# A change to a kernel

A Trainium2 kernel in Tile for eight cores. Each change is traced through the code before it is run; then its result is given, and at the end why.

## The inputs

From the reference program:

~~~python
D_MODEL = 1024
BATCH = 1
SEQ = 512
DEPTH = 2
CHUNK = 64
N_A_LAYERS = DEPTH // 2
N_B_LAYERS = DEPTH - N_A_LAYERS
EPS = 1e-6
SGU_BLOCK = 128
SGU_WIDTH = 2 * D_MODEL
SGU_GROUPS = 8
SGU_GROUP_DIM = SGU_WIDTH // SGU_GROUPS
N_HEADS = 16
HEAD_DIM = D_MODEL // N_HEADS
Q_BLOCK = 128
N_GROUPS = 4
EXPERTS_PER_GROUP = 8
N_EXPERTS = N_GROUPS * EXPERTS_PER_GROUP
TOP_K = 2
D_EXPERT = D_MODEL // 2
EXPERT_BLOCK = 128
kernel_name = "yoco_gmlp_fox_hmoe_trunk"
_drawn_inputs = setup_float32
def setup_float32(seed: int = 0) -> dict:
    key = jax.random.key(0)
    ks = jax.random.split(key, 32)
    def nrm(k, shape, scale):
        return jax.random.normal(k, shape, jnp.float32) * scale
    def gain(k, shape):
        return 1.0 + 0.02 * jax.random.normal(k, shape, jnp.float32)
    NA, NB, L = N_A_LAYERS, N_B_LAYERS, DEPTH
    return {
        "x": nrm(ks[0], (BATCH, SEQ, D_MODEL), 1.0),
        "a_norm": gain(ks[1], (NA, D_MODEL)),
        "a_w_in": nrm(ks[2], (NA, D_MODEL, 2 * SGU_WIDTH), D_MODEL ** -0.5),
        "a_b_in": nrm(ks[3], (NA, 2 * SGU_WIDTH), 0.01),
        "a_v_norm": gain(ks[4], (NA, SGU_WIDTH)),
        "a_w_s": nrm(ks[5], (NA, SGU_GROUPS, SGU_BLOCK, SGU_BLOCK), SGU_BLOCK ** -0.5),
        "a_b_s": gain(ks[6], (NA, SGU_GROUPS, SGU_BLOCK)),
        "a_w_out": nrm(ks[7], (NA, SGU_WIDTH, D_MODEL), SGU_WIDTH ** -0.5),
        "kv_norm": gain(ks[8], (D_MODEL,)),
        "kv_w": nrm(ks[9], (D_MODEL, 2 * D_MODEL + N_HEADS), D_MODEL ** -0.5),
        "kv_b_f": nrm(ks[10], (N_HEADS,), 0.01),
        "k_norm": gain(ks[11], (HEAD_DIM,)),
        "b_norm": gain(ks[12], (NB, D_MODEL)),
        "b_w_qg": nrm(ks[13], (NB, D_MODEL, 2 * D_MODEL), D_MODEL ** -0.5),
        "q_norm": gain(ks[14], (NB, HEAD_DIM)),
        "b_w_out": nrm(ks[15], (NB, D_MODEL, D_MODEL), D_MODEL ** -0.5),
        "m_norm": gain(ks[16], (L, D_MODEL)),
        "m_w_group": nrm(ks[17], (L, D_MODEL, N_GROUPS), D_MODEL ** -0.5),
        "m_b_group": nrm(ks[18], (L, N_GROUPS), 0.01),
        "m_w_expert": nrm(ks[19], (L, D_MODEL, N_EXPERTS), D_MODEL ** -0.5),
        "m_b_expert": nrm(ks[20], (L, N_EXPERTS), 0.01),
        "m_w1": nrm(ks[21], (L, N_EXPERTS, D_MODEL, D_EXPERT), D_MODEL ** -0.5),
        "m_w3": nrm(ks[22], (L, N_EXPERTS, D_MODEL, D_EXPERT), D_MODEL ** -0.5),
        "m_w2": nrm(ks[23], (L, N_EXPERTS, D_EXPERT, D_MODEL), D_EXPERT ** -0.5),
    }
def setup_float32(seed=0):
    import zlib
    import numpy as np
    out = dict(_drawn_inputs(seed))
    spreads = {}
    factors = {'a_b_in': 2.969,
     'kv_norm': 3.213,
     'kv_b_f': 8.0,
     'k_norm': 8.0,
     'b_norm': 4.08,
     'q_norm': 5.244,
     'm_b_group': 3.181,
     'm_b_expert': 3.165}
    for name, (base, spread) in spreads.items():
        noise = np.random.default_rng([zlib.crc32(name.encode()), seed]).standard_normal(out[name].shape)
        drawn = base * np.exp(spread * noise) if base else spread * noise
        out[name] = __import__('jax').numpy.asarray(drawn.astype(out[name].dtype))
    for name, factor in factors.items():
        out[name] = (out[name] * factor).astype(out[name].dtype)
    return out
def setup_inputs():
    return {k: jnp.asarray(v).astype(jnp.bfloat16) for k, v in setup_float32(0).items()}
~~~

## The kernel

This version passes the check below. Parts that the changes do not touch are left out, as marked.

~~~python
import concourse.tile as tile
import concourse.bass as bass
from concourse import mybir
from concourse.masks import make_identity
F32 = mybir.dt.float32
BF = mybir.dt.bfloat16
F16 = mybir.dt.float16
I32 = mybir.dt.int32
U32 = mybir.dt.uint32
ALU = mybir.AluOpType
ACT = mybir.ActivationFunctionType
AX = mybir.AxisListType
RG = [list(range(8))]
C = 80
EPS = 1e-6
def input_shard_spec():
    s = ("core_a", "core_b", "hbm")
    return {
        "m_w1": (None, s, None, None),
        "m_w3": (None, s, None, None),
        "m_w2": (None, s, None, None),
        "a_w_s": (None, s, None, None),
        "a_b_s": (None, s, None),
        "a_v_norm": (None, s),
    }
def kernel(tc, ins, outs):
    nc = tc.nc
    V, S, G, T, SP = nc.vector, nc.scalar, nc.gpsimd, nc.tensor, nc.sync
# ... lines 29 to 32 left out
    with es:
# ... lines 34 to 36 left out
        ps = es.enter_context(tc.psum_pool(name="ps", bufs=8))
        per = es.enter_context(tc.sbuf_pool(name="per", bufs=1))
        def psum(name, dt=F32):
            return ps.tile([128, 2048 // (4 if dt == F32 else 2)], dt, name=name, tag="ps")
        def a2a(dst, src, pattern, kind="rearrange"):
            with tc.collective(replica_groups=RG, shared_outs=[dst], sems=1) as cc:
                (recv,) = cc.sems
                inc = cc.remote_dma_broadcast_einops(dst, src, remote_sem=recv, **{kind: pattern})
                cc.wait_inc(recv, inc, acquire=[dst])
        phA = tc.sbuf_pool(name="phA", bufs=1)
        pa = phA.__enter__()
        x_sb = pa.tile([128, 4, 1024], BF, name="x_sb")
        VR = cst.tile([8, 128], BF, name="VR")
        S.dma_start(out=VR[:], in_=ins["a_norm"][0].rearrange("(a p) -> a p", p=128))
# ... lines 51 to 53 left out
        VL = cst.tile([34, 128], BF, name="VL")
        def rows(eng, t, r0, src, n):
            eng.dma_start(out=t[r0:r0 + n, :], in_=src.rearrange("(a p) -> a p", p=128))
        BR = cst.tile([1, 640], BF, name="BR")
        BL = cst.tile([1, 80], BF, name="BL")
        V.memset(BL[:], -1e30)
        win = pa.tile([128, 8, 512], BF, name="win")
        wi = ins["a_w_in"][0].rearrange("(a p) f -> p a f", p=128)
        SP.dma_start(out=win[:, :, 256:512], in_=wi[:, :, bass.ds(pid * 256 + 2048, 256)])
        VU = cst.tile([2, 128], BF, name="VU")
        SP.dma_start(out=VU[:], in_=ins["a_b_in"][0, bass.ds(pid * 256, 256)].rearrange("(a p) -> a p", p=128))
        SP.dma_start(out=BR[:, 0:256], in_=ins["a_b_in"][0:1, bass.ds(pid * 256 + 2048, 256)])
        S.dma_start(out=BR[:, 256:384], in_=ins["a_b_s"][0, 0:1, :])
        S.dma_start(out=BR[:, 384:640], in_=ins["a_v_norm"][0:1, :])
        SP.dma_start(out=win[:, :, 0:256], in_=wi[:, :, bass.ds(pid * 256, 256)])
        ws_sb = pa.tile([128, 128], BF, name="ws_sb")
        S.dma_start(out=ws_sb[:], in_=ins["a_w_s"][0, 0])
        xo = per.tile([128, 512], BF, name="xo")
        for n in range(2):
            SP.dma_start(out=xo[n * 64:(n + 1) * 64, :], in_=ins["x"][0, bass.ds(pid * 64, 64), n * 512:(n + 1) * 512])
        awo = [pa.tile([128, 8, 1024], BF, name=f"awo{h}") for h in range(2)]
        def load_awo(h):
            SP.dma_start(out=awo[h][:], in_=ins["a_w_out"][0, h * 1024:(h + 1) * 1024, :].rearrange("(a p) f -> p a f", p=128))
        load_awo(0)
        def gate(dst, src):
            G.tensor_copy(dst, src)
        def alloc_expert(l, e, pool):
            return dict(w1=pool.tile([128, 8, 512], BF, name=f"w1_{l}_{e}", tag="w1"),
                        w3=pool.tile([128, 8, 512], BF, name=f"w3_{l}_{e}", tag="w3"),
                        w2=pool.tile([128, 4, 1024], BF, name=f"w2_{l}_{e}", tag="w2"), l=l, e=e)
        def load_w(W, which, src=None, lo=0.0, hi=1.0):
            w = W[which]
            na = w.shape[1]
            aa = slice(int(lo * na), int(hi * na))
            if src is not None:
                gate(w[0:1, aa.start, 0:1], src)
            SP.dma_start(out=w[:, aa], in_=ins["m_" + which][W["l"], W["e"]].rearrange("(a p) f -> p a f", p=128)[:, aa])
        wall = per.tile([128, 8, 528], F16, name="wall")
# ... lines 92 to 96 left out
        def load_attn(wk_raw, wq_raw):
            SP.dma_start(out=wk_raw[:, :, 0:128], in_=kvv[:, :, bass.ds(pid * 128, 128)])
            SP.dma_start(out=wk_raw[:, :, 128:256], in_=kvv[:, :, bass.ds(pid * 128 + 1024, 128)])
            SP.dma_start(out=wk_raw[:, :, 256:272], in_=kvv[:, :, 2048:2064])
            SP.dma_start(out=wq_raw[:, :, 0:128], in_=qgv[:, :, bass.ds(pid * 128, 128)])
            SP.dma_start(out=wq_raw[:, :, 128:256], in_=qgv[:, :, bass.ds(pid * 128 + 1024, 128)])
        idf = cst.tile([128, 128], F32, name="idf")
        ones_f = cst.tile([128, 128], F32, name="ones_f")
        V.memset(ones_f[:], 1.0)
        G.affine_select(out=idf[:], in_=ones_f[:], pattern=[[-1, 128]], compare_op=ALU.is_equal, fill=0.0, base=0, channel_multiplier=1)
        jk = cst.tile([128, 512], BF, name="jk")
        V.memset(jk[:], 0.0)
        idb = cst.tile([128, 128], BF, name="idb")
        idh = cst.tile([128, 128], F16, name="idh")
        V.tensor_copy(idb[:], idf[:])
        V.tensor_copy(idh[:], idf[:])
        dup = cst.tile([64, 128], BF, name="dup")
        for h in range(2):
            V.tensor_copy(dup[:, h * 64:(h + 1) * 64], idf[0:64, 0:64])
        ones_b = cst.tile([128, 128], BF, name="ones_b")
        V.memset(ones_b[:], 1.0)
        hsum = cst.tile([128, 128], F32, name="hsum")
# ... lines 119 to 121 left out
        Lt = cst.tile([64, 128], BF, name="Lt")
        G.affine_select(out=Lt[:], in_=ones_b[0:64, :], pattern=[[0, 2], [1, 64]], compare_op=ALU.is_gt, fill=0.0, base=0, channel_multiplier=-1)
        negm = cst.tile([128, 128], BF, name="negm")
        zer = cst.tile([128, 128], BF, name="zer")
        V.memset(zer[:], 0.0)
        G.affine_select(out=negm[:], in_=zer[:], pattern=[[-1, 128]], compare_op=ALU.is_ge, fill=-1e30, base=0, channel_multiplier=1)
        ioc = cst.tile([128, 128], F16, name="ioc")
        iot = cst.tile([128, 32], F32, name="iot")
        G.iota(ioc[:], pattern=[[1, 128]], base=1, channel_multiplier=0, allow_small_or_imprecise_dtypes=True)
        G.iota(iot[:], pattern=[[1, 32]], base=0, channel_multiplier=0, allow_small_or_imprecise_dtypes=True)
        tri = cst.tile([128, 512], F16, name="tri")
# ... lines 133 to 135 left out
        rowm = cst.tile([128, 1], F32, name="rowm")
        selc = cst.tile([128, 1], F32, name="selc")
        V.scalar_tensor_tensor(out=rowm[:], in0=idf[:, 2:3], scalar=-1.0, in1=idf[:, 3:4], op0=ALU.mult, op1=ALU.subtract)
        V.scalar_tensor_tensor(out=rowm[:], in0=rowm[:], scalar=idf[:, 66:67], in1=idf[:, 67:68], op0=ALU.subtract, op1=ALU.subtract)
        V.scalar_tensor_tensor(out=selc[:], in0=idf[:, 1:2], scalar=idf[:, 3:4], in1=idf[:, 64:65], op0=ALU.add, op1=ALU.add)
        V.tensor_tensor(out=selc[:], in0=selc[:], in1=idf[:, 66:67], op=ALU.add)
        epsc = cst.tile([128, 1], F32, name="epsc")
        V.memset(epsc[:], EPS)
        bd64 = cst.tile([128, 128], BF, name="bd64")
# ... lines 145 to 147 left out
        mhalf = cst.tile([128, 16], F32, name="mhalf")
        V.memset(mhalf[:], -0.5)
        wr_raw = cst.tile([128, 2, 8, 40], BF, name="wr_raw")
        V.memset(wr_raw[:], 0.0)
        fzb = cst.tile([1, 16], BF, name="fzb")
# ... lines 153 to 159 left out
        def load_router(l):
            o = 40 * l
            G.dma_start(out=BL[:, o:o + 4], in_=ins["m_b_group"][l:l + 1, :])
            G.dma_start(out=BL[:, o + 8:o + 40], in_=ins["m_b_expert"][l:l + 1, :])
            G.dma_start(out=wr_raw[:, l, :, 0:4], in_=ins["m_w_group"][l].rearrange("(a p) f -> p a f", p=128))
            G.dma_start(out=wr_raw[:, l, :, 8:40], in_=ins["m_w_expert"][l].rearrange("(a p) f -> p a f", p=128))
# ... lines 166 to 168 left out
        vec = cst.tile([128, 46], F32, name="vec")
        V.tensor_copy(vec[:, 0:8], pv[:, 0:8])
        bcv = pa.tile([128, 512], F32, name="bcv")
        bc = cst.tile([128, 80], F32, name="bc")
        mask3 = cst.tile([128, 3, 4], F32, name="mask3")
# ... lines 174 to 179 left out
        def warm_pe(n):
            pj = psum("pj")
            for _ in range(n):
                T.matmul(pj[:], lhsT=idb[:], rhs=jk[:], start=True, stop=True)
        def rsqrt(dst, src, n, scale):
            V.tensor_scalar(out=dst, in0=src, scalar1=scale, scalar2=EPS, op0=ALU.mult, op1=ALU.add)
            G.tensor_tensor(out=dst, in0=dst, in1=mhalf[:, 0:n], op=ALU.pow)
        sq = pa.tile([128, 1024], BF, name="sq")
        ss = pa.tile([128, 4], F32, name="ss")
        rx = pa.tile([128, 4], F32, name="rx")
        xhi = pa.tile([128, 8, 512], F16, name="xhi")
        xlo = pa.tile([128, 8, 512], F16, name="xlo")
        pz = [psum(f"pz{t}") for t in range(4)]
        def vmm(d):
            for t in range(4):
                for xx in (xhi, xlo):
                    T.matmul(pz[t][:, 0:256], lhsT=xx[:, d, t * 128:(t + 1) * 128], rhs=win[:, d, 256:512],
                             start=d == 0 and xx is xhi, stop=d == 7 and xx is xlo)
# ... lines 198 to 219 left out
        vf = pa.tile([128, 4, 256], F32, name="vf")
        vss = pa.tile([128, 4], F32, name="vss")
# ... lines 222 to 227 left out
        bs4 = pa.tile([1, 4, 128], BF, name="bs4")
# ... lines 229 to 231 left out
        wsT = pa.tile([128, 128], BF, name="wsT")
# ... lines 233 to 235 left out
        for t in range(4):
            dg = pa.tile([128, 128], F32, name="dg", tag="dg", bufs=4)
            V.tensor_scalar(out=dg[:], in0=idf[:], scalar1=rx[:, t:t + 1], scalar2=None, op0=ALU.mult)
            dgs.append(dg)
        vsr = pa.tile([128, 8, 4], F32, name="vsr")
# ... lines 241 to 243 left out
        rv = pa.tile([128, 4], F32, name="rv")
        def rv_chain():
            vst = pa.tile([128, 4], F32, name="vst")
            V.tensor_reduce(out=vst[:], in_=vsr[:].rearrange("p r f -> p f r"), axis=AX.X, op=ALU.add)
            rsqrt(rv[:], vst[:], 4, 1.0 / 2048)
        uT = pa.tile([128, 2, 512], F32, name="uT")
        pu = []
        for j in range(2):
# ... lines 252 to 256 left out
            if j == 0:
# ... lines 258 to 260 left out
                rb = pa.tile([128, 512], F32, name="rb")
# ... lines 262 to 265 left out
        vhi = pa.tile([128, 4, 256], F16, name="vhi")
        vlo = pa.tile([128, 4, 256], F16, name="vlo")
# ... lines 268 to 270 left out
        V.tensor_tensor(out=uT[:, 1, :], in0=pu[1][:], in1=rb[:], op=ALU.mult)
        S.activation(out=uT[:, 1, :], in_=uT[:, 1, :], func=ACT.Gelu_apprx_tanh, bias=vec[:, 9:10])
        grs = []
        for j in range(2):
# ... lines 275 to 279 left out
            gs = pa.tile([128, 8, 2, 64], F16, name=f"gs{j}")
            t1 = pa.tile([128, 8, 64], F32, name="t1", tag="t1", bufs=2)
# ... lines 282 to 284 left out
            gr = pa.tile([128, 8, 2, 64], F16, name=f"gr{j}")
# ... lines 286 to 297 left out
        wr = cst.tile([128, 2, 8, 40], F32, name="wr")
        def fold_router(l):
            pb2 = psum("pb2")
            T.matmul(pb2[:, 0:40], lhsT=ones_b[0:1, :], rhs=BL[:, 40 * l:40 * l + 40], start=True, stop=True)
            V.tensor_copy(bc[:, 40 * l:40 * l + 40], pb2[:, 0:40])
            V.tensor_tensor(out=wr[:, l], in0=wr_raw[:, l], in1=vec[:, 28 + 8 * l:36 + 8 * l].unsqueeze(2).to_broadcast([128, 8, 40]), op=ALU.mult)
        fold_router(0)
        qg8 = cst.tile([128, 1], F32, name="qg8")
        V.tensor_scalar(out=qg8[:], in0=vec[:, 45:46], scalar1=0.125, scalar2=None, op0=ALU.mult)
        x1 = per.tile([128, 512], F32, name="x1")
# ... lines 308 to 316 left out
        V.tensor_tensor(out=x1[:], in0=po[:], in1=xo[:], op=ALU.add)
        phA.__exit__(None, None, None)
        def norm_row(xt, nm, mid=None):
            pbp = per
            s1 = pbp.tile([128, 1], F32, name="s1" + nm, tag="s1", bufs=2)
            j1 = pbp.tile([128, 512], F32, name="j1" + nm, tag="j1", bufs=1)
            S.activation(out=j1[:], in_=xt[:], func=ACT.Square, accum_out=s1[:])
            if mid:
                mid()
            p1 = psum("p1")
            T.matmul(p1[:, 0:1], lhsT=hsum[:], rhs=s1[:], start=True, stop=True)
            r1 = pbp.tile([128, 1], F32, name="r1" + nm, tag="r1", bufs=2)
            rsqrt(r1[:], p1[:, 0:1], 1, 1.0 / 1024)
            return r1
        raws = []
        def moe(l, xin, W, plan_h, plan_w, after):
            phM = tc.sbuf_pool(name=f"phM{l}", bufs=1)
            pbp = phM.__enter__()
            W = W + [alloc_expert(l, 3, pbp)]
            if l == 0:
                raws.append(pbp.tile([128, 8, 272], BF, name="wk_raw"))
                raws.append(pbp.tile([128, 8, 256], BF, name="wq_raw"))
# ... lines 339 to 344 left out
            xT = pbp.tile([128, 8, 64], F32, name="xT" + nm, tag="xT")
            def mid():
                V.tensor_copy(xT[:, 4:8].rearrange("p a q -> p (a q)"), px[:, 256:512])
                S.copy(xT[:, 0:4].rearrange("p a q -> p (a q)"), px[:, 0:256])
            r1 = norm_row(xin, nm, mid)
            S.preload_act_table_set("exp_and_others")
            hn = pbp.tile([128, 512], F16, name="hn" + nm, tag="hn")
            V.tensor_scalar(out=hn[:], in0=xin[:], scalar1=r1[:], scalar2=None, op0=ALU.mult)
            H = pbp.tile([128, 8, 512], F16, name="H" + nm, tag="H")
            P = pbp.tile([128, 8, 384], F16, name="P" + nm, tag="P")
            acc = pbp.tile([128, 8, 512], F16, name="acc" + nm, tag="acc")
            hids = [pbp.tile([128, 4, 96], F16, name=f"hid{e}" + nm, tag=f"hid{e}") for e in range(4)]
            G.memset(P[:, :, 256:384], 0.0)
            a2a(H[:], hn[:], "R p f -> S p R f", "repeat")
            for e in range(4):
                G.memset(hids[e][:, :, C:96], 0.0)
            plan_h(W, H[0:1, 0, 0:1])
            pl = psum("pl")
# ... lines 363 to 367 left out
            sm = pbp.tile([64, 512], F32, name="sm" + nm, tag="sm")
            L = sm[:, 0:40]
            V.scalar_tensor_tensor(out=L, in0=pl[0:64, 0:40], scalar=r1[0:64, :], in1=bc[0:64, bo:bo + 40], op0=ALU.mult, op1=ALU.add)
            t8g, t8e = sm[:, 40:48], sm[:, 48:56]
            ix = pbp.tile([64, 16], U32, name="ix" + nm, tag="ix")
# ... lines 373 to 376 left out
            ngm = sm[:, 72:73]
            V.tensor_scalar(out=ngm, in0=t8g[:, 0:1], scalar1=-1.0, scalar2=None, op0=ALU.mult)
            gs_, gw = sm[:, 73:74], sm[:, 74:75]
            S.activation(out=sm[:, 80:88], in_=sm[:, 0:8], func=ACT.Exp, bias=ngm, accum_out=gs_)
            pen = sm[:, 88:92]
            V.tensor_scalar(out=pen, in0=iot[0:64, 0:4], scalar1=ixf[:, 0:1], scalar2=-1e30, op0=ALU.not_equal, op1=ALU.mult)
# ... lines 383 to 389 left out
            V.tensor_tensor(out=dd, in0=t8e[:, 1:2], in1=t8e[:, 0:1], op=ALU.subtract)
            S.activation(out=ex, in_=dd, func=ACT.Exp)
            V.scalar_tensor_tensor(out=den, in0=ex, scalar=1.0, in1=gs_, op0=ALU.add, op1=ALU.mult)
            V.reciprocal(wa, den)
# ... lines 394 to 398 left out
            Wd = pbp.tile([64, 32], F32, name="Wd" + nm, tag="Wd")
            V.tensor_tensor(out=Wd[:], in0=wda, in1=wdb, op=ALU.add)
            Wl = pbp.tile([64, 8, 4], F32, name="Wl" + nm, tag="Wl")
# ... lines 402 to 404 left out
            M = pbp.tile([64, 8, 4], BF, name="M" + nm, tag="M")
            V.tensor_scalar(out=M[:], in0=Wl[:], scalar1=0.0, scalar2=None, op0=ALU.is_gt)
            pmd = psum("pmd")
            T.matmul(pmd[:, 0:32], lhsT=dup[:], rhs=M[:].rearrange("p r e -> p (r e)"), start=True, stop=True)
            md = pbp.tile([128, 32], F32, name="md" + nm, tag="md")
# ... lines 410 to 414 left out
            posm = pbp.tile([128, 8, 4], F16, name="posm" + nm, tag="posm")
# ... lines 416 to 424 left out
            Wl16 = pbp.tile([64, 8, 4], F16, name="Wl16" + nm, tag="Wl16")
# ... lines 426 to 430 left out
            xs = pbp.tile([128, 8, 4 * C], F16, name="xs" + nm, tag="xs")
            for jp in range(2):
                pgs = {(j, n): psum("pg") for j in (2 * jp, 2 * jp + 1) for n in range(2)}
                def gmm(j, R, ext):
                    for n in range(2):
                        pv_ = pgs[j, n][:, 0:4 * C].rearrange("p (e c) -> p e c", e=4)
                        np_ = slice(n * 64, (n + 1) * 64)
                        if ext:
                            T.matmul(pv_[:, :, 64:80], lhsT=H[np_, R, j * 128:(j + 1) * 128], rhs=P[np_, R, 256:384].rearrange("p (e c) -> p e c", e=4)[:, :, 0:16],
                                     start=False, stop=R == 7, skip_group_check=True)
                        else:
                            T.matmul(pv_[:, :, 0:64], lhsT=H[np_, R, j * 128:(j + 1) * 128], rhs=P[np_, R, 0:256].rearrange("p (e c) -> p e c", e=4),
                                     start=R == 0, stop=R == 7, skip_group_check=True)
                if jp == 0:
# ... lines 445 to 447 left out
                    for j in (0, 1):
                        for R in range(8):
                            gmm(j, R, True)
                else:
                    for j in (2, 3):
                        for R in range(8):
                            gmm(j, R, False)
                            gmm(j, R, True)
                for j in (2 * jp, 2 * jp + 1):
                    S.activation(out=xs[:, j, :], in_=pgs[j, 0][:, 0:4 * C], func=ACT.Copy, scale=vec[:, g0 + j:g0 + j + 1])
                    V.tensor_scalar(out=xs[:, 4 + j, :], in0=pgs[j, 1][:, 0:4 * C], scalar1=vec[:, g0 + 4 + j:g0 + 5 + j], scalar2=None, op0=ALU.mult)
            wsl = pbp.tile([128, 3], F32, name="wsl" + nm, tag="wsl")
            wsm = pbp.tile([128, 3, 4], F32, name="wsm" + nm, tag="wsm")
            sws, ys = [], []
            def prep_w():
                pws = psum("pws")
                for t in range(3):
                    for R in range(8):
                        T.matmul(pws[:, 4 * t:4 * t + 4], lhsT=P[0:64, R, t * 128:(t + 1) * 128], rhs=Wl16[0:64, R, :], start=R == 0, stop=R == 7)
                V.tensor_tensor(out=wsm[:].rearrange("p t e -> p (t e)"), in0=pws[:, 0:12], in1=mask3[:].rearrange("p t e -> p (t e)"), op=ALU.mult)
                V.tensor_reduce(out=wsl[:], in_=wsm[:], axis=AX.X, op=ALU.add)
            def prep_s(t):
                psw = psum("psw", F16)
                for R in range(8):
                    T.transpose(psw[:, R * 64:(R + 1) * 64], P[0:64, R, t * 128:(t + 1) * 128], idh[0:64, 0:64])
                sw = pbp.tile([128, 512], F16, name="sw" + nm, tag="sw", bufs=3)
                V.tensor_copy(sw[:], psw[:, 0:512])
                sws.append(sw)
            def up(e):
                w1, w3 = W[e]["w1"], W[e]["w3"]
                p1, p3 = psum("ph1"), psum("ph3")
                for (pw_, w) in ((p1, w1), (p3, w3)):
                    for h in range(4):
                        for d in range(8):
                            T.matmul(pw_[:, h * C:(h + 1) * C], lhsT=w[:, d, h * 128:(h + 1) * 128], rhs=xs[:, d, e * C:(e + 1) * C], start=d == 0, stop=d == 7)
                sl = pbp.tile([128, 4 * C], F32, name="sl" + nm, tag="sl", bufs=2)
                S.activation(out=sl[:], in_=p1[:, 0:4 * C], func=ACT.Silu)
                V.tensor_tensor(out=hids[e][:, :, 0:C], in0=p3[:, 0:4 * C].rearrange("p (a c) -> p a c", a=4), in1=sl[:].rearrange("p (a c) -> p a c", a=4), op=ALU.mult)
            def down(t):
                y = pbp.tile([128, 1024], F16, name="y" + nm, tag="y", bufs=3)
                for n in range(2):
                    py = psum("py")
                    for h in range(4):
                        if t < 2:
                            for q in range(2):
                                e = 2 * t + q
                                T.matmul(py[q * 64:(q + 1) * 64, :], lhsT=hids[e][:, h, 0:64], rhs=W[e]["w2"][:, h, n * 512:(n + 1) * 512], start=h == 0, stop=h == 3)
                        else:
                            for e in range(4):
                                T.matmul(py[e * 32:(e + 1) * 32, :], lhsT=hids[e][:, h, 64:96], rhs=W[e]["w2"][:, h, n * 512:(n + 1) * 512], start=h == 0, stop=h == 3,
                                         tile_position=(0, e * 32))
                    if n == 0:
                        S.activation(out=y[:, 0:512], in_=py[:], func=ACT.Copy, scale=wsl[:, t:t + 1])
                    else:
                        V.tensor_scalar(out=y[:, 512:1024], in0=py[:], scalar1=wsl[:, t:t + 1], scalar2=None, op0=ALU.mult)
                ys.append(y)
            prep_w()
            prep_s(0)
            up(0)
            prep_s(1)
            up(1)
            prep_s(2)
            up(2)
            down(0)
            mxt = pbp.tile([128, 1], F32, name="mxt" + nm, tag="mxt")
            mx = mxt[:]
            V.tensor_reduce(out=mx, in_=posm[:].rearrange("p r e -> p (r e)"), axis=AX.X, op=ALU.max)
            up(3)
            pmx = psum("pmx")
            T.transpose(pmx[0:1, 0:128], mx, idf[:])
            mx1 = sm[0:1, 257:258]
# ... lines 519 to 521 left out
            nri = pbp.tile([1, 1], I32, name="nri" + nm, tag="nri")
            V.tensor_scalar(out=thr, in0=cst_thr[:], scalar1=mx1, scalar2=None, op0=ALU.is_lt)
            V.tensor_reduce(out=cntf, in_=thr, axis=AX.X, op=ALU.add)
            V.tensor_copy(nri[:], cntf)
            down(1)
            nrv = nc.values_load(nri[0:1, 0:1], min_val=0, max_val=4, skip_runtime_bounds_check_because="a sum of four 0/1 flags")
            W3 = W[3]
            with tc.If(nrv > 0):
                with tc.For_i(0, nrv, 1) as it:
                    V.tensor_scalar(out=posm[:], in0=posm[:], scalar1=-float(C), scalar2=None, op0=ALU.add)
                    with tc.For_i(0, 4, 1) as e:
                        for w in ("w1", "w3", "w2"):
                            SP.dma_start(out=W3[w][:], in_=ins["m_" + w][l, bass.ds(e, 1)].rearrange("o (a p) f -> p (o a) f", p=128))
                        Pf = P[:].rearrange("p r c -> p (r c)")[:, 0:1024].rearrange("p (r c) -> p r c", r=8)
                        V.tensor_tensor(out=Pf, in0=ioc[:].unsqueeze(1).to_broadcast([128, 8, 128]),
                                        in1=posm[:, :, bass.ds(e, 1)].to_broadcast([128, 8, 128]), op=ALU.is_equal)
                        wle = pbp.tile([64, 8], F16, name="wle" + nm, tag="wle")
                        V.tensor_copy(wle[:], Wl[:, :, bass.ds(e, 1)].rearrange("p r o -> p (r o)"))
                        xg = pbp.tile([128, 1024], F16, name="xg" + nm, tag="xg")
                        for n in range(2):
                            pgx = psum("pgx")
                            for R in range(8):
                                T.matmul(pgx[:], lhsT=Pf[n * 64:(n + 1) * 64, R, :], rhs=H[n * 64:(n + 1) * 64, R, :], start=R == 0, stop=R == 7)
                            V.tensor_copy(xg[:, n * 512:(n + 1) * 512], pgx[:])
                        pxx = psum("pxx", F16)
                        for d in range(8):
                            T.transpose(pxx[:, d * 128:(d + 1) * 128], xg[:, d * 128:(d + 1) * 128], idh[:])
                        xss = xs[:].rearrange("p d c -> p (d c)")[:, 0:1024].rearrange("p (d c) -> p d c", d=8)
                        V.tensor_tensor(out=xss, in0=pxx[:].rearrange("p (d c) -> p d c", d=8), in1=vec[:, g0:g0 + 8].unsqueeze(2).to_broadcast([128, 8, 128]), op=ALU.mult)
                        q1, q3 = psum("q1"), psum("q3")
                        for (pw_, w) in ((q1, "w1"), (q3, "w3")):
                            for d in range(8):
                                T.matmul(pw_[:], lhsT=xss[:, d, :], rhs=W3[w][:, d, :], start=d == 0, stop=d == 7)
                        slx = pbp.tile([128, 512], F32, name="slx" + nm, tag="slx")
                        S.activation(out=slx[:], in_=q1[:], func=ACT.Silu)
                        hx = pbp.tile([128, 512], F16, name="hx" + nm, tag="hx")
                        V.tensor_tensor(out=hx[:], in0=q3[:], in1=slx[:], op=ALU.mult)
                        pht = psum("pht", F16)
                        for h in range(4):
                            T.transpose(pht[:, h * 128:(h + 1) * 128], hx[:, h * 128:(h + 1) * 128], idh[:])
                        hxT = pbp.tile([128, 512], F16, name="hxT" + nm, tag="hxT")
                        V.tensor_copy(hxT[:], pht[:, 0:512])
                        pwx = psum("pwx")
                        for R in range(8):
                            T.matmul(pwx[:, 0:1], lhsT=Pf[0:64, R, :], rhs=wle[0:64, R:R + 1], start=R == 0, stop=R == 7)
                        wsx = pbp.tile([128, 1], F32, name="wsx" + nm, tag="wsx")
                        V.tensor_copy(wsx[:], pwx[:, 0:1])
                        for n in range(2):
                            pyx = psum("pyx")
                            for h in range(4):
                                T.matmul(pyx[:], lhsT=hxT[:, h * 128:(h + 1) * 128], rhs=W3["w2"][:, h, n * 512:(n + 1) * 512], start=h == 0, stop=h == 3)
                            V.tensor_scalar(out=xg[:, n * 512:(n + 1) * 512], in0=pyx[:], scalar1=wsx[:], scalar2=None, op0=ALU.mult)
                        psx = psum("psx", F16)
                        for R in range(8):
                            T.transpose(psx[:, R * 64:(R + 1) * 64], Pf[0:64, R, :], idh[0:64, 0:64])
                        V.tensor_copy(hx[:], psx[:, 0:512])
                        for R in range(8):
                            pcx = psum("pcx")
                            for n in range(2):
                                T.matmul(pcx[n * 64:(n + 1) * 64, :], lhsT=hx[:, R * 64:(R + 1) * 64], rhs=xg[:, n * 512:(n + 1) * 512], start=True, stop=True)
                            V.tensor_tensor(out=acc[:, R, :], in0=pcx[:], in1=acc[:, R, :], op=ALU.add)
                    V.tensor_scalar(out=posm[:], in0=posm[:], scalar1=float(C) - 128.0, scalar2=None, op0=ALU.add)
            down(2)
            if l == 0:
                wk_raw, wq_raw = raws
                for d in range(8):
                    kn, bn = vec[:, 12 + d:13 + d], vec[:, 20 + d:21 + d]
                    S.activation(out=wall[:, d, 512:528], in_=wk_raw[:, d, 256:272], func=ACT.Copy, scale=kn)
                    S.activation(out=wall[:, d, 128:384], in_=wk_raw[:, d, 0:256], func=ACT.Copy, scale=kn)
                    S.activation(out=wall[:, d, 0:128], in_=wq_raw[:, d, 0:128], func=ACT.Copy, scale=bn)
                    S.activation(out=wall[:, d, 384:512], in_=wq_raw[:, d, 128:256], func=ACT.Copy, scale=bn)
            part = [pbp.tile([128, 8, 128], F16, name=f"part{q}" + nm, tag=f"part{q}") for q in range(4)]
            pr = [pbp.tile([128, 8, 128], F16, name=f"pr{q}" + nm, tag=f"pr{q}") for q in range(4)]
            xout = per.tile([128, 512], F32 if l == 0 else BF, name=f"xo{l}")
            fin = [pbp.tile([128, 8, 256], BF, name=f"fin{hf}" + nm, tag=f"fin{hf}") for hf in range(2)] if l == 1 else []
            with tc.collective(replica_groups=RG, shared_outs=[t[:] for t in pr + fin], sems=4 + 4 * l) as cc:
                inc, inf = {}, {}
                px2 = psum("px2")
                def comb(q):
                    for R4 in range(2):
                        pc = psum("pc")
                        for t in range(3):
                            for rr in range(4):
                                R = 4 * R4 + rr
                                for n in range(2):
                                    c0 = n * 512 + q * 128
                                    T.matmul(pc[n * 64:(n + 1) * 64, rr * 128:(rr + 1) * 128], lhsT=sws[t][:, R * 64:(R + 1) * 64], rhs=ys[t][:, c0:c0 + 128],
                                             start=t == 0 and rr == 0, stop=t == 2, skip_group_check=True)
                        V.tensor_tensor(out=part[q][:, 4 * R4:4 * R4 + 4, :], in0=pc[:].rearrange("p (r f) -> p r f", r=4), in1=acc[:, 4 * R4:4 * R4 + 4, q * 128:(q + 1) * 128], op=ALU.add)
                    inc[q] = cc.remote_dma_broadcast_einops(pr[q][:], part[q][:], remote_sem=cc.sems[q], rearrange="R p S f -> S p R f")
                def total(q):
                    cs = slice(q * 128, (q + 1) * 128)
                    cc.wait_inc(cc.sems[q], inc[q], acquire=[pr[q][:]])
                    for R in range(8):
                        T.matmul(px2[:, cs], lhsT=idh[:], rhs=pr[q][:, R, :], start=R == 0, stop=R == 7)
                    V.tensor_tensor(out=xout[:, cs], in0=px2[:, cs], in1=xin[:, cs], op=ALU.add)
                    if l == 1:
                        fo = fin[q // 2][:, :, (q % 2) * 128:(q % 2 + 1) * 128]
                        inf[q] = cc.remote_dma_broadcast_einops(fo, xout[:, cs], remote_sem=cc.sems[4 + q], repeat="R p f -> S p R f")
# ... lines 621 to 632 left out
            for hf in range(2 * l):
                for n in range(2):
                    (SP if n == 0 else S).dma_start(out=out[0, :, n * 512 + hf * 256:n * 512 + (hf + 1) * 256].rearrange("(r p) f -> p r f", p=64), in_=fin[hf][n * 64:(n + 1) * 64, :, :])
            after(part[3][0:1, 7, 127:128])
            phM.__exit__(None, None, None)
            return xout
        cst_thr = cst.tile([1, 4], F32, name="cst_thr")
        G.iota(cst_thr[:], pattern=[[128, 4]], base=C, channel_multiplier=0, allow_small_or_imprecise_dtypes=True)
        def plan_end(g):
            pass
        def plan_h0(W, g):
            pass
        def plan_w0(W, g):
            load_w(W[2], "w1", g)
            load_w(W[2], "w3")
            load_w(W[1], "w2")
            load_w(W[2], "w2")
            for w in ("w1", "w3", "w2"):
                load_w(W[3], w)
            load_attn(*raws)
        W1 = []
        def after0(g):
            W1.extend(alloc_expert(1, e, wts) for e in range(3))
            load_w(W1[0], "w1", g)
        x2 = moe(0, x1, W0, plan_h0, plan_w0, after0)
        phB = tc.sbuf_pool(name="phB", bufs=1)
        r2 = norm_row(x2, "x2")
        pbp = phB.__enter__()
        bwo = pbp.tile([128, 8, 1024], BF, name="bwo")
        xn = pbp.tile([128, 512], F16, name="xn")
        S.preload_act_table_set("natural_log_exp_and_others")
        V.tensor_scalar(out=xn[:], in0=x2[:], scalar1=r2[:], scalar2=None, op0=ALU.mult)
        pxt = psum("pxt", F16)
        warm_pe(4)
        for j in range(4):
            T.transpose(pxt[:, j * 128:(j + 1) * 128], xn[:, j * 128:(j + 1) * 128], idh[:])
        xts = pbp.tile([128, 512], F16, name="xts")
        V.tensor_copy(xts[:], pxt[:, 0:512])
        warm_pe(2)
        QX = [pbp.tile([128, 512], F16, name=f"QX{h}") for h in range(2)]
        KX = [pbp.tile([128, 512], F16, name=f"KX{h}") for h in range(2)]
        FLx = pbp.tile([128, 8, 128], F16, name="FLx")
# ... lines 675 to 678 left out
        XT = pbp.tile([128, 8, 8, 64], F16, name="XT")
        FL = pbp.tile([128, 8, 4], F16, name="FL")
        fl = pbp.tile([128, 8, 2, 2], F16, name="fl")
        fa = pbp.tile([128, 16], F32, name="fa")
        fs = pbp.tile([128, 16], F32, name="fs")
        with tc.collective(replica_groups=RG, shared_outs=[XT[:], FL[:]], sems=2) as cc:
# ... lines 685 to 688 left out
            for a in range(8):
                j, n = a // 2, a % 2
                for hh in range(2):
                    T.matmul(pf[hh * 64:(hh + 1) * 64, 0:16], lhsT=xts[:, a * 64:(a + 1) * 64], rhs=wall[:, n * 4 + j, 512:528], start=False, stop=a == 7)
            S.activation(out=fa[:], in_=pf[:, 0:16], func=ACT.Abs)
            S.activation(out=fa[:], in_=fa[:], func=ACT.Exp, scale=-1.0)
            S.activation(out=fa[:], in_=fa[:], func=ACT.Ln, bias=1.0)
            V.scalar_tensor_tensor(out=fs[:], in0=pf[:, 0:16], scalar=0.0, in1=fa[:], op0=ALU.min, op1=ALU.subtract)
            fsv = fs[:].rearrange("p (s h) -> p s h", h=2).unsqueeze(2).to_broadcast([128, 8, 2, 2])
            V.tensor_copy(fl[:], fsv)
            V.tensor_tensor(out=fl[64:128], in0=fsv[64:128], in1=fl[64:128], op=ALU.subtract)
            inc.append(cc.remote_dma_broadcast_einops(FL[:], fl[:].rearrange("p s d h -> p (s d h)"), remote_sem=cc.sems[1], rearrange="R p (S e) -> S p R e"))
            fold_router(1)
            warm_pe(12)
# ... lines 703 to 706 left out
        load_w(W1[0], "w3")
        load_w(W1[0], "w2")
        for w in ("w1", "w3"):
            load_w(W1[1], w)
        ncum = pbp.tile([128, 512], F16, name="ncum")
        def proj(p, c0, aa):
            for a in aa:
                j, n = a // 2, a % 2
                T.matmul(p[:].rearrange("p (r q) -> p r q", r=8), lhsT=wall[:, n * 4 + j, c0:c0 + 128], rhs=XT[:, :, a, :], start=a == 0, stop=a == 7)
        pk, pq, pgt = psum("pk"), psum("pq"), psum("pgt")
        vv = pbp.tile([128, 4, 128], F16, name="vv")
        vT = pbp.tile([128, 512], F16, name="vT")
        pvs = {}
        def vproj(aa):
            if aa[0] == 0:
                pvs["p"] = psum("pvp")
            proj(pvs["p"], 256, aa)
        def vtr():
            pvt = pvs["t"] = psum("pvt", F16)
            for t in range(4):
                T.transpose(pvt[:, t * 128:(t + 1) * 128], vT[:, t * 128:(t + 1) * 128], idh[:])
        def vevac():
            V.tensor_copy(vv[:].rearrange("p a c -> p (a c)"), pvs["t"][:, 0:512])
        pss = [psum("pss") for _ in range(2)]
        rrs = [pbp.tile([128, 512], F32, name="rr", tag="rr", bufs=2) for _ in range(2)]
        def qksq(i):
            sqb = pbp.tile([128, 512], BF, name="sqb", tag="sqb", bufs=2)
            S.activation(out=sqb[:], in_=(pk, pq)[i][:], func=ACT.Square)
            T.matmul(pss[i][:], lhsT=bd64[:], rhs=sqb[:], start=True, stop=True)
        def qkrs(i):
            S.activation(out=rrs[i][:], in_=pss[i][:], func=ACT.Ln, scale=1.0 / 64, bias=epsc[:])
            S.activation(out=rrs[i][:], in_=rrs[i][:], func=ACT.Exp, scale=-0.5)
        def qkmul(i):
            for h in range(2):
                hp = slice(h * 64, (h + 1) * 64)
                V.scalar_tensor_tensor(out=(KX, QX)[i][h][hp, :], in0=(pk, pq)[i][hp, :], scalar=vec[hp, 44:45] if i == 0 else qg8[hp, :], in1=rrs[i][hp, :], op0=ALU.mult, op1=ALU.mult)
# ... lines 743 to 750 left out
        for R in range(8):
# ... lines 752 to 763 left out
        gt = pbp.tile([128, 512], F32, name="gt")
        oT = pbp.tile([128, 8, 64], F16, name="oT")
        blocks = [(i, h) for i in (3, 2, 1, 0) for h in range(2)]
        st = [dict() for _ in blocks]
        def stA(b):
            i, h = blocks[b]
            K = (i + 1) * 128
            pS = st[b]["pS"] = psum("pS")
            T.matmul(pS[:, 0:K], lhsT=QX[h][:, i * 128:(i + 1) * 128], rhs=KX[h][:, 0:K], start=True, stop=False, skip_group_check=True)
            T.matmul(pS[:, i * 128:K], lhsT=idb[:], rhs=negm[:], start=False, stop=True, skip_group_check=True)
        def stB1(b):
            i, h = blocks[b]
            K = (i + 1) * 128
            pS = st[b]["pS"]
            nmx = st[b]["nmx"] = pbp.tile([128, 3], F32, name="nmx", tag="nmx", bufs=8)
            V.tensor_reduce(out=nmx[:, 0:1], in_=pS[:, 0:K], axis=AX.X, op=ALU.max, negate=True)
            Pp = st[b]["Pp"] = pbp.tile([128, 512], F16, name="Pp", tag="Pp", bufs=4)
            S.activation(out=Pp[:, 0:K], in_=pS[:, 0:K], func=ACT.Exp, bias=nmx[:, 0:1], accum_out=nmx[:, 1:2])
        def stB2(b):
            i, h = blocks[b]
            K = (i + 1) * 128
            nmx, Pp = st[b]["nmx"], st[b]["Pp"]
            V.reciprocal(nmx[:, 2:3], nmx[:, 1:2])
            V.tensor_scalar(out=Pp[:, 0:K], in0=Pp[:, 0:K], scalar1=nmx[:, 2:3], scalar2=None, op0=ALU.mult)
        def stC(b):
            i, h = blocks[b]
            K = (i + 1) * 128
            Pp = st[b]["Pp"]
            pT = psum("pT", F16)
            for kk in range(i + 1):
                T.transpose(pT[:, kk * 128:(kk + 1) * 128], Pp[:, kk * 128:(kk + 1) * 128], idh[:])
            st[b]["pT"] = pT
        def stC2(b):
            i, h = blocks[b]
            K = (i + 1) * 128
            PT = st[b]["PT"] = pbp.tile([128, 512], F16, name="PT", tag="PT", bufs=4)
            if b in (1, 3):
                V.tensor_copy(PT[:, 0:K], st[b]["pT"][:, 0:K])
            else:
                S.copy(PT[:, 0:K], st[b]["pT"][:, 0:K])
        def stD(b):
            i, h = blocks[b]
            hp = slice(h * 64, (h + 1) * 64)
            if h == 0:
                st[b]["pO"] = psum("pO")
            pO = st[b - h]["pO"]
            for kk in range(i + 1):
                T.matmul(pO[hp, 0:128], lhsT=vv[:, kk, hp], rhs=st[b]["PT"][:, kk * 128:(kk + 1) * 128], start=kk == 0, stop=kk == i)
        def stE(b):
            i, h = blocks[b]
            if h == 1:
                V.scalar_tensor_tensor(out=oT[:, 2 * i:2 * i + 2, :].rearrange("p a q -> p (a q)"), in0=gt[:, i * 128:(i + 1) * 128], scalar=1.0, in1=st[b - 1]["pO"][:, 0:128], op0=ALU.add, op1=ALU.mult)
        def at(b, f):
            if 0 <= b < 8:
                f(b)
# ... lines 819 to 836 left out
        oR = pbp.tile([128, 8, 64], F16, name="oR")
# ... lines 838 to 842 left out
        for R in range(8):
            for n in range(2):
                T.matmul(pw3[n * 64:(n + 1) * 64, :], lhsT=oR[:, R, :], rhs=bwo[:, R, n * 512:(n + 1) * 512], start=R == 0, stop=R == 7)
        x3 = per.tile([128, 512], F32, name="x3")
        V.tensor_tensor(out=x3[:], in0=pw3[:], in1=x2[:], op=ALU.add)
        phB.__exit__(None, None, None)
        def plan_w1(W, g):
            load_w(W[2], "w3", g)
            load_w(W[2], "w2")
            for w in ("w1", "w3", "w2"):
                load_w(W[3], w)
        x4 = moe(1, x3, W1, plan_h0, plan_w1, plan_end)
~~~

## The check

Each version is built for the chip and then run in the instruction-level simulator with its race detector on. The run must end, and the outputs must be finite and agree with the reference within bounds. A version can fail by a data race, a semaphore race, a deadlock, NaN or inf, wrong values, a read of memory that it has not written, or a refusal by the build. The simulator fills memory that was never written with NaN and refuses most reads of bytes that still belong to an earlier tile. Tile gives a tile its slot at its first write; tiles of one tag take their slots in the order in which the code first writes them, while other ready work may be reordered; a deadlock over slots is found when the kernel is built.

## Change 1, to the kernel above

~~~diff
--- before.py
+++ after.py
@@ -483,24 +483,27 @@
                 sl = pbp.tile([128, 4 * C], F32, name="sl" + nm, tag="sl", bufs=2)
                 S.activation(out=sl[:], in_=p1[:, 0:4 * C], func=ACT.Silu)
                 V.tensor_tensor(out=hids[e][:, :, 0:C], in0=p3[:, 0:4 * C].rearrange("p (a c) -> p a c", a=4), in1=sl[:].rearrange("p (a c) -> p a c", a=4), op=ALU.mult)
+            def down_mm(t, n):
+                py = psum("py")
+                for h in range(4):
+                    if t < 2:
+                        for q in range(2):
+                            e = 2 * t + q
+                            T.matmul(py[q * 64:(q + 1) * 64, :], lhsT=hids[e][:, h, 0:64], rhs=W[e]["w2"][:, h, n * 512:(n + 1) * 512], start=h == 0, stop=h == 3)
+                    else:
+                        for e in range(4):
+                            T.matmul(py[e * 32:(e + 1) * 32, :], lhsT=hids[e][:, h, 64:96], rhs=W[e]["w2"][:, h, n * 512:(n + 1) * 512], start=h == 0, stop=h == 3,
+                                     tile_position=(0, e * 32))
+                return py
+            def down_ev(t, n, py):
+                if n == 0:
+                    ys.append(pbp.tile([128, 1024], F16, name="y" + nm, tag="y", bufs=3))
+                    S.activation(out=ys[t][:, 0:512], in_=py[:], func=ACT.Copy, scale=wsl[:, t:t + 1])
+                else:
+                    V.tensor_scalar(out=ys[t][:, 512:1024], in0=py[:], scalar1=wsl[:, t:t + 1], scalar2=None, op0=ALU.mult)
             def down(t):
-                y = pbp.tile([128, 1024], F16, name="y" + nm, tag="y", bufs=3)
                 for n in range(2):
-                    py = psum("py")
-                    for h in range(4):
-                        if t < 2:
-                            for q in range(2):
-                                e = 2 * t + q
-                                T.matmul(py[q * 64:(q + 1) * 64, :], lhsT=hids[e][:, h, 0:64], rhs=W[e]["w2"][:, h, n * 512:(n + 1) * 512], start=h == 0, stop=h == 3)
-                        else:
-                            for e in range(4):
-                                T.matmul(py[e * 32:(e + 1) * 32, :], lhsT=hids[e][:, h, 64:96], rhs=W[e]["w2"][:, h, n * 512:(n + 1) * 512], start=h == 0, stop=h == 3,
-                                         tile_position=(0, e * 32))
-                    if n == 0:
-                        S.activation(out=y[:, 0:512], in_=py[:], func=ACT.Copy, scale=wsl[:, t:t + 1])
-                    else:
-                        V.tensor_scalar(out=y[:, 512:1024], in0=py[:], scalar1=wsl[:, t:t + 1], scalar2=None, op0=ALU.mult)
-                ys.append(y)
+                    down_ev(t, n, down_mm(t, n))
             prep_w()
             prep_s(0)
             up(0)
@@ -512,7 +515,6 @@
             mxt = pbp.tile([128, 1], F32, name="mxt" + nm, tag="mxt")
             mx = mxt[:]
             V.tensor_reduce(out=mx, in_=posm[:].rearrange("p r e -> p (r e)"), axis=AX.X, op=ALU.max)
-            up(3)
             pmx = psum("pmx")
             T.transpose(pmx[0:1, 0:128], mx, idf[:])
             mx1 = sm[0:1, 257:258]
@@ -523,7 +525,8 @@
             V.tensor_scalar(out=thr, in0=cst_thr[:], scalar1=mx1, scalar2=None, op0=ALU.is_lt)
             V.tensor_reduce(out=cntf, in_=thr, axis=AX.X, op=ALU.add)
             V.tensor_copy(nri[:], cntf)
-            down(1)
+            up(3)
+            py10 = down_mm(1, 0)
             nrv = nc.values_load(nri[0:1, 0:1], min_val=0, max_val=4, skip_runtime_bounds_check_because="a sum of four 0/1 flags")
             W3 = W[3]
             with tc.If(nrv > 0):
@@ -581,6 +584,8 @@
                                 T.matmul(pcx[n * 64:(n + 1) * 64, :], lhsT=hx[:, R * 64:(R + 1) * 64], rhs=xg[:, n * 512:(n + 1) * 512], start=True, stop=True)
                             V.tensor_tensor(out=acc[:, R, :], in0=pcx[:], in1=acc[:, R, :], op=ALU.add)
                     V.tensor_scalar(out=posm[:], in0=posm[:], scalar1=float(C) - 128.0, scalar2=None, op0=ALU.add)
+            down_ev(1, 0, py10)
+            down_ev(1, 1, down_mm(1, 1))
             down(2)
             if l == 0:
                 wk_raw, wq_raw = raws
~~~

### Trace

1. The diff, hunk by hunk.
 - Hunk 1 splits `down(t)` into `down_mm(t, n)`, which writes PSUM tile `py` of tag "ps", and `down_ev(t, n, py)`, which writes `ys[t]` of tag "y", bufs=3. `down(t)` now calls the pair for n = 0, 1.
 - Hunk 2 removes `up(3)` from its place before `pmx`.
 - Hunk 3 puts `up(3)` after `V.tensor_copy(nri[:], cntf)`. It replaces `down(1)` by `py10 = down_mm(1, 0)` before `values_load`.
 - Hunk 4 adds `down_ev(1, 0, py10)` and `down_ev(1, 1, down_mm(1, 1))` after the `If` and before `down(2)`.

2. Does the split of hunk 1 alter a product? For t = 0, `down_mm(0, 0)` runs h = 0..3 and q = 0, 1 with e = 0, 1. It writes `py[0:64]` and `py[64:128]` with 512 fp32 columns, which is 2048 bytes or one bank. `start=h == 0` and `stop=h == 3` are as before. The two groups lie on partitions 0-63 and 64-127, so they are in different quadrants; the Trainium skill's PSUM page makes the region cleared by a first matmul the bank times the quadrants written, so neither group clears the other's bits. For t = 2, e = 0..3 writes rows 32e..32e+31, one quadrant each. Nothing changes in the arithmetic.

3. Is `ys[t]` the right tile at each use? The calls in order are `down(0)`, then `down_ev(1, 0, ...)`, `down_ev(1, 1, ...)`, `down(2)`. The append happens only at n == 0. The list has length 0, 1 and 2 at the three appends, so `ys[0]`, `ys[1]` and `ys[2]` exist when their index is used, and the n = 1 call writes columns 512:1024 of the same tile. Three tiles in three slots all live until `comb`, as before. Columns 0:512 come from ScalarE and 512:1024 from VectorE, so all 1024 are written before `comb` reads `ys[t][:, c0:c0 + 128]`, with c0 at most 512 + 384 = 896.

4. `up(3)` moved past `pmx`. It reads `xs[:, d, 240:320]`, `W[3]["w1"]` and `W[3]["w3"]`, and writes `ph1`, `ph3`, `sl` and `hids[3][:, :, 0:C]`. The instructions it now follows are the `pmx` transpose, the left-out 519-521, the `thr`, `cntf` and `nri` writes. The printed ones touch `mx`, `idf`, `pmx`, `sm`, `nri` and `cst_thr`, none of which `up(3)` writes. Lines 519-521 are left out and their exact writes are not judged.
 Could the order of first writes now lock up? The order of tag "ps" becomes ..., the two `py` of `down(0)`, `pmx`, `ph1`, `ph3`, `py10`. `pmx` needs only `mx`, reduced by VectorE from `posm`, which needs nothing from `up(3)`. The earlier tiles are evacuated by work that does not depend on `up(3)`. So `pmx` gets a slot and no cycle arises.

5. Does `up(3)` still read `xs` and `W[3]` before the overflow loop reuses them? The loop writes `xss`, a view of the first 1024 columns of `xs`, and DMAs into `W3[w][:]`. `up(3)` is still in front of `with tc.If(nrv > 0):`, so it traces before those writes and Tile orders them after its reads. `hids[3]` columns C:96 come from `G.memset(hids[e][:, :, C:96], 0.0)`, far earlier. Closed.

6. `down_mm(1, 0)` before the If reads `hids[2]` and `hids[3]` columns 0:64 and `w2` of experts 2 and 3, columns 0:512. `hids[3]` comes from `up(3)`, the line before. `W[3]["w2"]` was loaded by the plan; its call is in left-out lines, but the earlier `down(1)` read it at this place too and nothing of the load moves.

7. Now `down_mm(1, 1)` after the If: which `w2` does it see? The operands are `W[2]["w2"]` and `W[3]["w2"]` at columns 512:1024. The loop overwrites `W3["w2"]` with `W3 = W[3]`. Inner trips when the branch is taken: e = 0 loads `ins["m_w2"][l, 0]`, e = 1 loads expert 1, and the last trip, e = 3, loads expert 3. After each outer trip `W3` therefore holds expert 3, with the layout `"o (a p) f -> p (o a) f"`, which for o = 1 is the `"(a p) f -> p a f"` of `load_w`. `alloc_expert(l, 3, pbp)` has e = 3. So the bytes equal the original ones on both paths: zero trips leave them untouched, any positive count ends on expert 3.
 The half before the If and the half after it use the same weights. Tile tracks the last DMA as writer before the matmul reads. Closed by `tc.For_i(0, 4, 1)`.

8. Other operands read after the If. The loop's writes are `posm`, `W3`, `Pf` (in `P`), `wle`, `xg`, `xss` (in `xs`), `slx`, `hx`, `hxT`, `wsx`, `acc` and PSUM tiles. `hids[2]`, `hids[3]`, `W[2]["w2"]` and `wsl` are not among them. `wsl` was reduced in `prep_w` from `wsm`, and `wsx` is a different tile. So `scale=wsl[:, 1:2]` and `scalar1=wsl[:, 1:2]` hold the same value as before.

9. `py10` stays live across the If. Its last reader is `down_ev(1, 0, py10)` afterwards, so one of the 8 banks is kept while the loop asks for more. Per inner trip the loop takes `pgx` twice, `pxx`, `q1`, `q3`, `pht`, `pwx`, `pyx` twice, `psx` and `pcx` eight times: 18 tiles, more than eight.
 Would one of them wait for `py10`'s slot? Tile takes a slot from the free pool, not by fixed turn, so seven banks suffice if every loop tile is released inside the loop. Each one is: `pgx` by the copy to `xg`, `pxx` by `xss`, `q1` by Silu, `q3` by `hx`, `pht` by `hxT`, `pwx` by `wsx`, `pyx` by `xg`, `psx` by `hx`, `pcx` by the add to `acc`. The largest set live together in the written order is `q1` with `q3`, two tiles, so seven free banks leave room. No loop instruction depends on the evacuation after the If.
 Older tiles such as `ph1` and `ph3` are released by `up(3)`'s own Silu and multiply, traced before the If.

10. Can a loop matmul overwrite or clear `py10`? `start` clears bits only in its own 2 KiB bank, and two live tiles never share a bank. All four h steps of `py10` end before the If, so its accumulation is finished and only data is kept. A ScalarE read of `py10` afterwards meets no PE write in that bank, because the slot is released only after the read.

11. Waits across the branch. ScalarE's read of `py10` needs PE's completion from before the If, whether the branch is skipped or taken. Tile makes these waits itself; the code has no hand-written semaphore here, and the collective's `cc.sems` come later. `down(2)` already needs such an edge, from VectorE's `hids[3]` before the If to PE after it.

12. Engine legality: a ScalarE read of PSUM into SBUF F16 and a VectorE `tensor_scalar` with one PSUM input are the former instructions, moved. SBUF is unchanged: no tile, tag or size is added.

13. Weighing: the riskiest accesses are `W[3]["w2"]` read after the loop, closed by the last trip e = 3, and the bank held by `py10`, closed by the other seven banks with all loop tiles released inside the loop. What remains is how the builder carries a PSUM slot across a conditional block. The forecast is that it passes.

Verdict before the run: it passes the check (chance of passing: 89 in 100).

### Result

The version deadlocked.

~~~text
concourse.bass_interp.DeadlockException: Deadlock detected!
Tile pgx_1317 (needed by I-1284, BassTileConditionalBlock from kernel.py::532) is waiting for a slot of tag 'ps' of pool 'ps' (bufs=8); only 1 of that tag's slots is held (by py_1268), but this control-flow block can't start until as many are free as its body uses.
If the tiles on a line above must be live at the same time, raise bufs= for their tag or give some of them another tag.
Core 0, ins I-1443, InstActivation from kernel.py::501 deadlocked waiting for instruction I-1284, BassTileConditionalBlock from kernel.py::532 to start in instruction I-1443
Core 0, ins I-1445, InstMatmult from kernel.py::492 deadlocked waiting for instruction I-1284, BassTileConditionalBlock from kernel.py::532 to start in instruction I-1445
Core 0, ins I-1445, InstMatmult from kernel.py::492 deadlocked waiting for instruction I-1438, InstMatmult from kernel.py::584 to start in instruction I-1445
Core 0, ins I-1446, InstMatmult from kernel.py::492 deadlocked waiting for instruction I-1312, InstDMACopy from kernel.py::537 to complete in instruction I-1446
Core 0, ins I-1446, InstMatmult from kernel.py::492 deadlocked waiting for instruction I-1445, InstMatmult from kernel.py::492 to start in instruction I-1446
Core 0, ins I-1446, InstMatmult from kernel.py::492 deadlocked waiting for instruction I-1438, InstMatmult from kernel.py::584 to start in instruction I-1446
Core 0, ins I-1447, InstMatmult from kernel.py::492 deadlocked waiting for instruction I-1446, InstMatmult from kernel.py::492 to start in instruction I-1447
Core 0, ins I-1448, InstMatmult from kernel.py::492 deadlocked waiting for instruction I-1312, I
~~~

## Trying a fix

The message says that `pgx_1317`, first PSUM tile of the conditional block I-1284 at line 532, waits for a slot of tag 'ps' although only `py_1268` holds one of 8. The block starts only when as many slots are free as its body uses. An inner trip writes 18 tiles of that tag (`pgx` to the eight `pcx`), so its demand must be all 8; 7 are free. `py_1268` is `py10`. Its reader, activation I-1443 at line 501, stands behind the block and waits for it to start: a cycle. Hunk 4's `down_ev(1, 0, py10)` after the `If` set it off. I-1445 and I-1446 at line 492, from `down_mm(1, 1)`, only queue behind; the I-1448 line is cut. The evacuation can be traced before the `If`; placed after `values_load`, it leaves the split and the move of `up(3)` intact.

~~~diff
--- before.py
+++ after.py
@@ -530,4 +530,5 @@
             nrv = nc.values_load(nri[0:1, 0:1], min_val=0, max_val=4, skip_runtime_bounds_check_because="a sum of four 0/1 flags")
             W3 = W[3]
+            down_ev(1, 0, py10)
             with tc.If(nrv > 0):
                 with tc.For_i(0, nrv, 1) as it:
@@ -585,5 +586,4 @@
                             V.tensor_tensor(out=acc[:, R, :], in0=pcx[:], in1=acc[:, R, :], op=ALU.add)
                     V.tensor_scalar(out=posm[:], in0=posm[:], scalar1=float(C) - 128.0, scalar2=None, op0=ALU.add)
-            down_ev(1, 0, py10)
             down_ev(1, 1, down_mm(1, 1))
             down(2)
~~~

`py10` is read by ScalarE before the block, so its slot returns and all eight can be free. `ys[1]` now stays live across the `If`, half written, in its own slot of tag "y", as `ys[0]` already does; the loop takes none of them. `down_mm(1, 1)` follows the block as `down(2)` does and finds expert 3 in `W3["w2"]`. The remaining risk is a second fault behind the deadlock, which seems small. Chance of passing: 92 in 100.

The patched version passed the check.

The run confirms that, with `down_ev(1, 0, py10)` traced before the `If`, the block gets its slots and the outputs pass, with `ys[1]` half written across it; the patched version was not run on a chip. It does not print how many slots the body needs. The patch cures the fault and keeps the split, the moved `up(3)` and the later `down_mm(1, 1)`. It gives up evacuating `py10` after the block.

## Why change 1 failed

The rule that decides the case stands in the message: a control-flow block "can't start until as many are free as its body uses". The slots are claimed for the whole body at its start, so releases inside the loop do not lower the claim. The message prints no figure for it. That it is all eight follows from the code: 18 tiles are drawn from `bufs=8`, one held slot was enough to stop the block, and before the change the same body built with eight.

What protected these lines before the change was the place of `down(1)`: it evacuated both its `py` tiles before the block, so no "ps" tile of `down(1)` lived across it.

On a chip. The build stops while the instructions are being ordered, so no program exists and nothing reaches a chip.

The trace in hindsight. Step 9 went wrong. It counted 18 tiles correctly, then stated: "Tile takes a slot from the free pool, not by fixed turn, so seven banks suffice if every loop tile is released inside the loop." That assumed that slots could be recycled within the block while one stays held outside.

"No loop instruction depends on the evacuation after the If" also missed the reverse dependence: the block's start needs the slot that the evacuation frees, and the evacuation is ordered after the block.

The printed code had the numbers: one `py10` alive across `tc.If`, 18 tiles from `psum(...)` per inner trip, `bufs=8`. An `If` is scheduled as a discrete unit, which pointed to counting slots for the whole body.

Step 13 repeated the error when it called the bank held by `py10` closed by the other seven banks. It left open "how the builder carries a PSUM slot across a conditional block" but still forecast a pass. Steps 3 and 7 hold, and the patched version rests on them: `ys[1]` exists at its second half, and `W3["w2"]` holds expert 3 after the loop.

To carry over. When a change leaves a tile live across an `If` or loop block, add the slots held outside to those the whole body claims of that tag at its start, not to the most it has live at one moment. Here a body of 18 tiles claims all eight slots. Compare the sum with `bufs`.
